# A change to a kernel

A Trainium2 kernel in Tile for eight cores. Each change is traced through the code before it is run; then its result is given, and at the end why.

## The inputs

From the reference program:

~~~python
D_MODEL = 2048
BATCH = 1
SEQ = 256
DEPTH = 1
FOX_HEADS = 8
FOX_HEAD_DIM = 128
FOX_BLOCK = 128
GDN_HEADS = 8
GDN_HEAD_DIM = 128
GDN_CONV = 4
GDN_CHUNK = 64
MLSTM_HEADS = 8
MLSTM_QK_DIM = 64
MLSTM_V_DIM = 128
MLSTM_CHUNK = 64
D_FF = 5632
FFN_CONV = 3
N_BRANCH = 3
EPS = 1e-6
FOX_W = FOX_HEADS * FOX_HEAD_DIM
GDN_W = GDN_HEADS * GDN_HEAD_DIM
MLSTM_QK_W = MLSTM_HEADS * MLSTM_QK_DIM
MLSTM_V_W = MLSTM_HEADS * MLSTM_V_DIM
IN_SPLITS = (
    ("fox_q", FOX_W), ("fox_k", FOX_W), ("fox_v", FOX_W), ("fox_f", FOX_HEADS),
    ("gdn_qkv", 3 * GDN_W), ("gdn_z", GDN_W), ("gdn_b", GDN_HEADS), ("gdn_a", GDN_HEADS),
    ("ml_q", MLSTM_QK_W), ("ml_k", MLSTM_QK_W), ("ml_v", MLSTM_V_W),
    ("ml_i", MLSTM_HEADS), ("ml_f", MLSTM_HEADS), ("ml_o", MLSTM_V_W),
    ("gate", N_BRANCH * D_MODEL),
)
D_IN = sum(w for _, w in IN_SPLITS)
kernel_name = "hybrid_fox_gdn_mlstm_convffn"
~~~

The reference program's inputs, by name, type and shape, before any split over the cores:

~~~text
x: bfloat16 [1, 256, 2048]
norm_mix_g: bfloat16 [1, 2048]
w_in: bfloat16 [1, 2048, 16424]
fox_f_bias: bfloat16 [1, 8]
gdn_conv_w: bfloat16 [1, 4, 3072]
gdn_a_log: bfloat16 [1, 8]
gdn_dt_bias: bfloat16 [1, 8]
gdn_norm_g: bfloat16 [1, 128]
ml_i_bias: bfloat16 [1, 8]
ml_f_bias: bfloat16 [1, 8]
ml_norm_g: bfloat16 [1, 128]
gate_bias: bfloat16 [1, 6144]
w_fox_proj: bfloat16 [1, 1024, 2048]
w_gdn_proj: bfloat16 [1, 1024, 2048]
w_ml_proj: bfloat16 [1, 1024, 2048]
w_out: bfloat16 [1, 2048, 2048]
norm_ffn_g: bfloat16 [1, 2048]
w_up: bfloat16 [1, 2048, 11264]
ffn_conv_w: bfloat16 [1, 3, 11264]
w_down: bfloat16 [1, 5632, 2048]
norm_final_g: bfloat16 [2048]
~~~

## The kernel

This version passes the check below.

~~~python
from concourse import mybir
import concourse.bass as bass
from concourse.masks import make_identity
BF = mybir.dt.bfloat16
F32 = mybir.dt.float32
A = mybir.AluOpType
AF = mybir.ActivationFunctionType
X = mybir.AxisListType.X
EPS = 1e-6
GROUP = [list(range(8))]
AX = ("core_a", "core_b", "hbm")
NEG = -1e30
def input_shard_spec():
    return {
        "fox_f_bias": (None, AX),
        "gdn_a_log": (None, AX),
        "gdn_dt_bias": (None, AX),
        "ml_i_bias": (None, AX),
        "ml_f_bias": (None, AX),
        "w_fox_proj": (None, None, AX),
        "w_gdn_proj": (None, None, AX),
        "w_ml_proj": (None, None, AX),
        "w_out": (None, None, AX),
        "w_down": (None, None, AX),
        "norm_ffn_g": (None, AX),
        "norm_final_g": (AX,),
    }
def kernel(tc, ins, outs):
    nc = tc.nc
    with tc.sbuf_pool(name="wt", bufs=1) as wt, tc.sbuf_pool(name="sb", bufs=1) as sb, \
            tc.sbuf_pool(name="rot", bufs=2) as rot, \
            tc.psum_pool(name="mm", bufs=3) as pmm, tc.psum_pool(name="sm", bufs=5) as psm, \
            tc.manual_schedule(engines={mybir.EngineType.PE}):
        body(tc, nc, ins, outs, wt, sb, rot, pmm, psm)
def body(tc, nc, ins, outs, wt, sb, rot, pmm, psm):
    V, S, G, T = nc.vector, nc.scalar, nc.gpsimd, nc.tensor
    pid = nc.partition_id()
    x = ins["x"][0]
    w_in = ins["w_in"][0]
    w_up = ins["w_up"][0]
    def mmp(shape=(128, 256), dt=F32):
        return pmm.tile(list(shape), dt, name="mmt", tag="mm")
    def smp(shape, dt=F32):
        return psm.tile(list(shape), dt, name="smt", tag="sm")
    def ag(dst, src, stream):
        with tc.collective(replica_groups=GROUP, shared_outs=[dst], sems=1, stream=stream) as cc:
            (recv,) = cc.sems
            nd = len(src.shape)
            names = "abcd"[: nd - 1]
            pat = "R p " + " ".join(names) + " -> S p R " + " ".join(names)
            inc = cc.remote_dma_broadcast_einops(dst, src, remote_sem=recv, repeat=pat)
            cc.wait_inc(recv, 16, acquire=[dst])
    xt = wt.tile([128, 2, 2048], BF, name="xt", tag="xt")
    for hf in range(2):
        for t in range(2):
            nc.sync.dma_start(out=xt[:, t, hf * 1024:(hf + 1) * 1024],
                              in_=x[t * 128:(t + 1) * 128, hf * 1024:(hf + 1) * 1024])
    idf = sb.tile([128, 128], F32, name="idf")
    make_identity(nc, idf[:])
    idb = sb.tile([128, 128], BF, name="idb")
    V.tensor_copy(out=idb[:], in_=idf[:])
    stg = sb.tile([64, 128], BF, name="stg")
    V.memset(stg[:], 0.0)
    sga = sb.tile([16, 128], BF, name="sga")
    dum = sb.tile([1, 1], F32, name="dum")
    V.memset(dum[:], 0.0)
    S.activation(out=dum[:], in_=dum[:], func=AF.Tanh)
    nc.scalar.dma_start(out=sga[:], in_=ins["norm_mix_g"][0].rearrange("(k p) -> k p", p=128))
    cw = ins["gdn_conv_w"][0].rearrange("j (t c) -> j t c", t=3)
    for j in range(4):
        nc.gpsimd.dma_start(out=stg[16 + 3 * j:19 + 3 * j, :], in_=cw[j, :, bass.ds(pid * 128, 128)])
    nc.gpsimd.dma_start(out=stg[28:29, :], in_=ins["gdn_norm_g"][0:1, :])
    nc.gpsimd.dma_start(out=stg[29:30, :], in_=ins["ml_norm_g"][0:1, :])
    nc.gpsimd.dma_start(out=stg[36:38, :], in_=ins["norm_ffn_g"][0].rearrange("(k p) -> k p", p=128))
    prm = sb.tile([128, 6], BF, name="prm")
    V.memset(prm[:], 0.0)
    for i, n in ((4, "ml_f_bias"), (2, "gdn_dt_bias"), (5, "gdn_a_log"), (0, "fox_f_bias"), (3, "ml_i_bias")):
        nc.gpsimd.dma_start(out=prm[:, i:i + 1], in_=ins[n][0:1, 0:1].partition_broadcast(128).rearrange("a b c -> a (b c)"))
    sgb = sb.tile([6, 128], BF, name="sgb")
    wk = w_in.rearrange("(k p) c -> p k c", p=128)
    chain = []
    def bulk(out, in_, depth=2):
        i = nc.sync.dma_start(out=out, in_=in_)
        if len(chain) >= depth:
            tc.add_manual_dep(i.ins, chain[-depth].ins.name,
                              mybir.DependencyInfo(mybir.DependencyClass.Sync, mybir.DependencyReason.DATA),
                              reason="bound the loads in flight")
        chain.append(i)
    def wload(name, parts):
        n = sum(p[1] for p in parts)
        t = wt.tile([128, 16, n], BF, name=name, tag=name)
        o = 0
        for off, w in parts:
            bulk(t[:, :, o:o + w], wk[:, :, bass.ds(pid * w + off, w)])
            o += w
        return t
    w_gk = wload("w_gk", [(3080 + 1024, 128)])
    goff = pid * 1024 + (pid + 5) // 8 * 8 + (pid + 4) // 8 * 1024 + (pid + 2) // 8 * 1040 + (pid + 1) // 8 * 16
    w_grp = [wt.tile([128, 2, 16, 256], BF, name=f"w_grp{i}", tag=f"grp{i}") for i in range(2)]
    wsa = sb.tile([128, 16, 40], BF, name="wsa")
    for i in range(4):
        bulk(w_grp[i // 2][:, i % 2], wk[:, :, bass.ds(goff + 256 * i, 256)])
        if i == 0:
            nc.sync.dma_start(out=wsa[:, :, 0:8], in_=wk[:, :, 3072:3080])
            nc.sync.dma_start(out=wsa[:, :, 8:24], in_=wk[:, :, 7176:7192])
            nc.sync.dma_start(out=wsa[:, :, 24:40], in_=wk[:, :, 9240:9256])
    w_qk = wload("w_qk", [(7192, 64), (7704, 64)])
    gb = ins["gate_bias"][0].rearrange("(b c) -> b c", b=3)
    for b in range(3):
        nc.sync.dma_start(out=sgb[2 * b:2 * b + 2, :],
                          in_=gb[b, bass.ds(pid * 256, 256)].rearrange("(j p) -> j p", p=128))
    BO = (2, 0, 1)
    w_gate = {b: wload(f"w_gate{b}", [(10280 + 2048 * b, 256)]) for b in BO}
    w_pr = {}
    for b in BO:
        n = ("w_fox_proj", "w_gdn_proj", "w_ml_proj")[b]
        t = wt.tile([128, 8, 256], BF, name=n + "_t")
        bulk(t[:], ins[n][0].rearrange("(k p) c -> p k c", p=128))
        w_pr[b] = t
    w_o = wt.tile([128, 16, 256], BF, name="w_o", tag="xt")
    for h in range(2):
        bulk(w_o[:, h * 8:h * 8 + 8, :], ins["w_out"][0][h * 1024:(h + 1) * 1024, :].rearrange("(k p) c -> p k c", p=128))
    xs = sb.tile([128, 2, 256], BF, name="xs")
    bulk(xs[:], x[:, bass.ds(pid * 256, 256)].rearrange("(t p) c -> p t c", p=128))
    wuk = w_up.rearrange("(k p) c -> p k c", p=128)
    wua = wt.tile([128, 16, 2, 256], BF, name="wua", tag="grp0")
    for kk in range(2):
        for h in range(2):
            bulk(wua[:, kk * 8:(kk + 1) * 8, h, :], wuk[:, kk * 8:(kk + 1) * 8, bass.ds(pid * 704 + 5632 * h, 256)])
    wub = [wt.tile([128, 8, 2, 448], BF, name=f"wub{kk}", tag=("grp1", "wub1")[kk]) for kk in range(2)]
    def load_wub(kk):
        for h in range(2):
            bulk(wub[kk // 2][:, kk % 2 * 4:kk % 2 * 4 + 4, h, :],
                 wuk[:, kk * 4:(kk + 1) * 4, bass.ds(pid * 704 + 5632 * h + 256, 448)])
    load_wub(0)
    load_wub(1)
    def wu(k, h, i):
        if i < 2:
            return wua[:, k, h, i * 128:(i + 1) * 128]
        return wub[k // 8][:, k % 8, h, (i - 2) * 128:(i - 1) * 128]
    fst = sb.tile([36, 128], BF, name="fst")
    V.memset(fst[:], 0.0)
    fcw = ins["ffn_conv_w"][0].rearrange("j (h c) -> j h c", h=2)
    for j in range(3):
        for h in range(2):
            r0 = (j * 2 + h) * 6
            nc.sync.dma_start(out=fst[r0:r0 + 5, :],
                                in_=fcw[j, h, bass.ds(pid * 704, 640)].rearrange("(a p) -> a p", p=128))
            nc.sync.dma_start(out=fst[r0 + 5:r0 + 6, h * 64:h * 64 + 64],
                                in_=fcw[j, h:h + 1, bass.ds(pid * 704 + 640, 64)])
    gfin = sb.tile([128, 256], BF, name="gfin")
    nc.sync.dma_start(out=gfin[:], in_=ins["norm_final_g"][:].partition_broadcast(128))
    gps0 = smp([128, 16], BF)
    T.transpose(gps0[:], sga[:], idb[0:16, 0:16])
    gmx = sb.tile([128, 16], F32, name="gmx")
    V.tensor_copy(out=gmx[:], in_=gps0[:])
    gmix = gmx[:]
    xT = wt.tile([128, 16, 256], BF, name="xT", tag="xT")
    for k2 in range(8):
        ps = pmm.tile([128, 2, 2, 128], BF, name="xps", tag="mm")
        for kk in range(2):
            for t in range(2):
                k = k2 * 2 + kk
                T.transpose(ps[:, kk, t, :], xt[:, t, k * 128:(k + 1) * 128], idb[:])
        for kk in range(2):
            k = k2 * 2 + kk
            V.tensor_scalar(out=xT[:, k, :], in0=ps[:, kk].rearrange("p a b -> p (a b)"),
                            scalar1=gmix[:, k:k + 1], scalar2=None, op0=A.mult)
    ssx = sb.tile([128, 2, 2], F32, name="ssx")
    junk = wt.tile([128, 1024], BF, name="junk", tag="ybr0")
    for hf in range(2):
        for t in range(2):
            S.activation(out=junk[:], in_=xt[:, t, hf * 1024:(hf + 1) * 1024], func=AF.Square, accum_out=ssx[:, hf, t:t + 1])
    onesf = sb.tile([128, 128], F32, name="onesf")
    V.memset(onesf[:], 1.0)
    halfn = sb.tile([128, 8], F32, name="halfn")
    V.memset(halfn[:], -0.5)
    rstd = sb.tile([128, 2], F32, name="rstd")
    V.tensor_tensor(out=rstd[:], in0=ssx[:, 0, :], in1=ssx[:, 1, :], op=A.add)
    V.tensor_scalar(out=rstd[:], in0=rstd[:], scalar1=1.0 / 2048, scalar2=EPS, op0=A.mult, op1=A.add)
    G.tensor_tensor(out=rstd[:], in0=rstd[:], in1=halfn[:, 0:2], op=A.pow)
    hrstd = sb.tile([128, 2], F32, name="hrstd")
    V.tensor_scalar(out=hrstd[:], in0=rstd[:], scalar1=0.5, scalar2=None, op0=A.mult)
    def bcast(dst, col2):
        ps = smp([128, 2, 128])
        for t in range(2):
            T.matmul(ps[:, t, :], lhsT=col2[:, t:t + 1].to_broadcast([128, 128]), rhs=idf[:], start=True, stop=True)
        V.tensor_copy(out=dst, in_=ps[:].rearrange("p a b -> p (a b)"))
    def proj_T(ps, w, c0, cn):
        for k in range(16):
            T.matmul(ps, lhsT=w[:, k, c0:c0 + cn], rhs=xT[:, k, :], start=(k == 0), stop=(k == 15))
    def proj_tok(ps, w, t, n):
        for k in range(16):
            T.matmul(ps, lhsT=xT[:, k, t * 128:(t + 1) * 128], rhs=w(k), start=(k == 0), stop=(k == 15))
    def filler():
        for h in range(8):
            ps = mmp()
            for k in range(16):
                T.matmul(ps[:], lhsT=w_grp[h // 4][:, h // 2 % 2, k, h % 2 * 128:h % 2 * 128 + 128], rhs=xT[:, k, :],
                         start=(k == 0), stop=(k == 15))
                if k == 15:
                    V.tensor_tensor(out=snd[:, h, :], in0=ps[:], in1=rb[:], op=A.mult)
                    if h == 7:
                        with tc.collective(replica_groups=GROUP, shared_outs=[rcv[:]], sems=1, stream="a2a") as cc:
                            (recv,) = cc.sems
                            cc.remote_dma_broadcast_einops(rcv[:], snd[:], remote_sem=recv, rearrange="R p S f -> S p R f")
                            cc.wait_inc(recv, 16, acquire=[rcv[:]])
                yield
        ps = mmp()
        for k in range(16):
            T.matmul(ps[:], lhsT=w_qk[:, k, :], rhs=xT[:, k, :], start=(k == 0), stop=(k == 15))
            if k == 15:
                V.tensor_tensor(out=mq[:], in0=ps[0:64, :], in1=rb[0:64, :], op=A.mult)
                V.tensor_tensor(out=mk[:], in0=ps[64:128, :], in1=rb[64:128, :], op=A.mult)
            yield
        for b in BO:
            for j in range(2):
                ps = mmp()
                for k in range(16):
                    T.matmul(ps[:], lhsT=w_gate[b][:, k, j * 128:(j + 1) * 128], rhs=xT[:, k, :], start=(k == 0), stop=(k == 15))
                    if k == 15:
                        gt = rot.tile([128, 256], F32, name="gt", tag="f256", bufs=5)
                        V.tensor_tensor(out=gt[:], in0=ps[:], in1=rb[:], op=A.mult)
                        i = b * 2 + j
                        S.activation(out=thg[:, i, :], in_=gt[:], func=AF.Tanh, scale=0.5, bias=hgb[:, i:i + 1])
                    yield
    snd = wt.tile([128, 8, 256], BF, name="snd", tag="w_gk")
    rcv = wt.tile([128, 8, 256], BF, name="rcv", tag="yall")
    mq = sb.tile([64, 256], BF, name="mq")
    mk = sb.tile([64, 256], BF, name="mk")
    thg = sb.tile([128, 6, 256], BF, name="thg")
    fl = filler()
    given = [0]
    def fill(n):
        for _ in range(n):
            if next(fl, 1) is None:
                given[0] += 1
    def fill_to(n):
        fill(max(0, n - given[0]))
    ps = mmp()
    proj_T(ps[:], w_gk, 0, 128)
    rb = sb.tile([128, 256], F32, name="rb")
    bcast(rb[:], rstd[:])
    xk = sb.tile([128, 256], BF, name="xk")
    V.tensor_tensor(out=xk[:], in0=ps[:], in1=rb[:], op=A.mult)
    pps = smp([128, 64], BF)
    T.transpose(pps[:], stg[:], idb[0:64, 0:64])
    par = sb.tile([128, 64], F32, name="par")
    V.tensor_copy(out=par[:], in_=pps[:])
    diag = sb.tile([128, 12, 128], BF, name="diag")
    def mkdiag(ti, eng):
        for j in range(ti, 12, 3):
            eng.tensor_scalar(out=diag[:, j, :], in0=idb[:], scalar1=par[:, 16 + j:17 + j], scalar2=None, op0=A.mult)
    mkdiag(1, V)
    u = {}
    def conv_silu(nm, src, ti):
        cv = smp([128, 256])
        for j in (3, 2, 1, 0):
            T.matmul(cv[:, 3 - j:256], lhsT=diag[:, j * 3 + ti, :], rhs=src[:, 0:253 + j], start=(j == 3), stop=(j == 0))
        th = rot.tile([128, 256], F32, name="th", tag="f256", bufs=5)
        S.activation(out=th[:], in_=cv[:], func=AF.Tanh, scale=0.5)
        uu = sb.tile([128, 256], BF, name="u" + nm)
        V.scalar_tensor_tensor(out=uu[:], in0=th[:], scalar=1.0, in1=cv[:], op0=A.add, op1=A.mult)
        u[nm] = uu
    def rnorm(nm):
        ssp = smp([128, 2])
        sq = rot.tile([128, 256], BF, name="sq")
        S.activation(out=sq[:], in_=u[nm][:], func=AF.Square)
        for t in range(2):
            T.matmul(ssp[:, t:t + 1], lhsT=sq[:, t * 128:(t + 1) * 128], rhs=onesb[:, 0:1], start=True, stop=True)
        rn = sb.tile([128, 2], F32, name="rn" + nm)
        V.tensor_scalar(out=rn[:], in0=ssp[:], scalar1=4 * EPS, scalar2=None, op0=A.add)
        G.tensor_tensor(out=rn[:], in0=rn[:], in1=halfn[:, 0:2], op=A.pow)
        return rn[:]
    onesb = sb.tile([128, 128], BF, name="onesb")
    V.memset(onesb[:], 1.0)
    zeros = sb.tile([128, 256], F32, name="zeros")
    V.memset(zeros[:], 0.0)
    I32 = mybir.dt.int32
    ii = sb.tile([128, 2, 128], I32, name="ii")
    G.iota(ii[:, 0, :], pattern=[[1, 128]], base=0, channel_multiplier=0)
    G.iota(ii[:, 1, :], pattern=[[0, 128]], base=0, channel_multiplier=1)
    fi = sb.tile([128, 2, 128], F32, name="fi")
    V.tensor_copy(out=fi[:], in_=ii[:])
    xr = sb.tile([128, 128], F32, name="xr")
    V.tensor_tensor(out=ii[:, 0, :], in0=ii[:, 0, :], in1=ii[:, 1, :], op=A.bitwise_xor)
    V.tensor_copy(out=xr[:], in_=ii[:, 0, :])
    up = sb.tile([128, 128], F32, name="up")
    V.tensor_tensor(out=up[:], in0=fi[:, 0, :], in1=fi[:, 1, :], op=A.is_ge)
    sup = sb.tile([128, 128], F32, name="sup")
    V.tensor_tensor(out=sup[:], in0=fi[:, 0, :], in1=fi[:, 1, :], op=A.is_gt)
    slo = sb.tile([128, 128], F32, name="slo")
    V.tensor_tensor(out=slo[:], in0=fi[:, 0, :], in1=fi[:, 1, :], op=A.is_lt)
    cmask = sb.tile([128, 128], BF, name="cmask")
    V.tensor_scalar(out=cmask[:], in0=sup[:], scalar1=NEG, scalar2=None, op0=A.mult)
    lm = sb.tile([128, 7, 128], BF, name="lm")
    gk = [sb.tile([128, 128], BF, name=f"gk{i}") for i in range(2)]
    V.memset(gk[1][:], 0.0)
    for k in range(6, -1, -1):
        g0, g1 = gk[k % 2], gk[(k + 1) % 2]
        V.scalar_tensor_tensor(out=g0[:], in0=xr[:], scalar=float(1 << k), in1=slo[:], op0=A.is_ge, op1=A.mult)
        V.tensor_tensor(out=lm[:, k, :], in0=g1[:], in1=g0[:], op=A.subtract)
    lmT0 = sb.tile([128, 128], F32, name="lmT0")
    V.scalar_tensor_tensor(out=lmT0[:], in0=xr[:], scalar=1.0, in1=sup[:], op0=A.is_equal, op1=A.mult)
    V.tensor_scalar(out=lmT0[:], in0=lmT0[:], scalar1=-1.0, scalar2=None, op0=A.mult)
    mmask = sb.tile([128, 3, 128], F32, name="mmask")
    V.tensor_scalar(out=mmask[:, 0, :], in0=up[:], scalar1=0.125, scalar2=None, op0=A.mult)
    V.memset(mmask[:, 1, :], 0.125)
    V.tensor_scalar(out=mmask[:, 2, :], in0=up[:], scalar1=0.125, scalar2=None, op0=A.mult)
    fill_to(16)
    conv_silu("k", xk, 1)
    sm = sb.tile([128, 2, 5, 8], F32, name="smg")
    for t in range(2):
        ps = smp([128, 40])
        proj_tok(ps[:], lambda k: wsa[:, k, :], t, 40)
        V.tensor_scalar(out=sm[:, t].rearrange("p a b -> p (a b)"), in0=ps[:], scalar1=rstd[:, t:t + 1], scalar2=None, op0=A.mult)
    pre = sb.tile([128, 2, 5], F32, name="pre")
    V.tensor_copy(out=pre[:].unsqueeze(3), in_=sm[:, :, :, bass.ds(pid, 1)])
    for t in range(2):
        V.tensor_tensor(out=pre[:, t, :], in0=pre[:, t, :], in1=prm[:, 0:5], op=A.add)
    sgn = sb.tile([128, 5], F32, name="sgn")
    V.memset(sgn[:], -1.0)
    V.memset(sgn[:, 1:4], 1.0)
    yy = sb.tile([128, 2, 5], F32, name="yy")
    for t in range(2):
        V.tensor_tensor(out=yy[:, t, :], in0=pre[:, t, :], in1=sgn[:], op=A.mult)
    ab = sb.tile([128, 10], F32, name="ab")
    yf = yy[:].rearrange("p a b -> p (a b)")
    V.scalar_tensor_tensor(out=ab[:], in0=yf, scalar=-1.0, in1=yf, op0=A.mult, op1=A.min)
    S.activation(out=ab[:], in_=ab[:], func=AF.Exp)
    ea = sb.tile([128, 1], F32, name="ea")
    S.activation(out=ea[:], in_=prm[:, 5:6], func=AF.Exp)
    S.activation(out=ab[:], in_=ab[:], func=AF.Ln, bias=1.0)
    sp = sb.tile([128, 2, 5], F32, name="sp")
    V.scalar_tensor_tensor(out=sp[:].rearrange("p a b -> p (a b)"), in0=yf, scalar=0.0, in1=ab[:], op0=A.max, op1=A.add)
    gg = sb.tile([128, 2], F32, name="gg")
    V.tensor_scalar(out=gg[:], in0=sp[:, :, 2], scalar1=ea[:], scalar2=-1.0, op0=A.mult, op1=A.mult)
    thb = sb.tile([128, 2], F32, name="thb")
    S.activation(out=thb[:], in_=pre[:, :, 1], func=AF.Tanh, scale=0.5)
    beta = sb.tile([128, 2], F32, name="beta")
    V.tensor_scalar(out=beta[:], in0=thb[:], scalar1=1.0, scalar2=0.5, op0=A.add, op1=A.mult)
    hbeta = sb.tile([128, 2], F32, name="hbeta")
    V.tensor_scalar(out=hbeta[:], in0=beta[:], scalar1=0.5, scalar2=None, op0=A.mult)
    fill_to(32)
    rk = rnorm("k")
    fill_to(44)
    gps = smp([128, 4])
    T.matmul(gps[:, 0:2], lhsT=up[:], rhs=gg[:], start=True, stop=True)
    T.matmul(gps[:, 2:4], lhsT=onesf[:], rhs=gg[:], start=True, stop=True)
    gam = sb.tile([128, 4], F32, name="gam")
    V.tensor_copy(out=gam[:], in_=gps[:])
    eg = sb.tile([128, 2], F32, name="eg")
    S.activation(out=eg[:], in_=gam[:, 0:2], func=AF.Exp)
    gl = sb.tile([128, 2], F32, name="gl")
    V.tensor_tensor(out=gl[:], in0=gam[:, 2:4], in1=gam[:, 0:2], op=A.subtract)
    egl = sb.tile([128, 2], F32, name="egl")
    S.activation(out=egl[:], in_=gl[:], func=AF.Exp)
    fill_to(52)
    gbc = smp([128, 2, 128])
    for t in range(2):
        T.matmul(gbc[:, t, :], lhsT=gg[:, t:t + 1].to_broadcast([128, 128]), rhs=up[:], start=True, stop=True)
    egbc = sb.tile([128, 128], F32, name="egbc")
    S.activation(out=egbc[:], in_=gbc[:, 1, :], func=AF.Exp)
    ETi = sb.tile([128, 2, 128], F32, name="ETi")
    ETs = sb.tile([128, 2, 128], F32, name="ETs")
    Es = sb.tile([128, 2, 128], F32, name="Es")
    for t in range(2):
        V.tensor_scalar(out=ETi[:, t, :], in0=gbc[:, t, :], scalar1=gam[:, t:t + 1], scalar2=0.0, op0=A.subtract, op1=A.min)
        V.tensor_scalar(out=Es[:, t, :], in0=gbc[:, t, :], scalar1=gam[:, t:t + 1], scalar2=0.0, op0=A.subtract, op1=A.max)
    S.activation(out=ETi[:], in_=ETi[:], func=AF.Exp)
    S.activation(out=Es[:], in_=Es[:], func=AF.Exp, scale=-1.0)
    for t in range(2):
        G.tensor_tensor(out=ETs[:, t, :], in0=ETi[:, t, :], in1=sup[:], op=A.mult)
        G.tensor_tensor(out=ETi[:, t, :], in0=ETi[:, t, :], in1=up[:], op=A.mult)
        G.tensor_tensor(out=Es[:, t, :], in0=Es[:, t, :], in1=slo[:], op=A.mult)
    rkb = sb.tile([128, 2], F32, name="rkb")
    V.tensor_tensor(out=rkb[:], in0=rk, in1=beta[:], op=A.mult)
    rkbg = sb.tile([128, 2], F32, name="rkbg")
    V.tensor_tensor(out=rkbg[:], in0=rkb[:], in1=eg[:], op=A.mult)
    rkg = sb.tile([128, 2], F32, name="rkg")
    V.tensor_tensor(out=rkg[:], in0=rk, in1=egl[:], op=A.mult)
    vb = sb.tile([128, 2, 128], BF, name="vb")
    kn = sb.tile([128, 2, 2, 128], BF, name="kn")
    kT = sb.tile([128, 2, 2, 128], BF, name="kT")
    kbg = sb.tile([128, 128], BF, name="kbg")
    kg = sb.tile([128, 128], BF, name="kg")
    MT = sb.tile([128, 2, 128], BF, name="MT")
    AT = sb.tile([128, 2, 128], BF, name="AT")
    TU = [None, None]
    hgb = sb.tile([128, 6], F32, name="hgb")
    gbp = smp([128, 6], BF)
    T.transpose(gbp[:], sgb[:], idb[0:6, 0:6])
    V.tensor_scalar(out=hgb[:], in0=gbp[:], scalar1=0.5, scalar2=None, op0=A.mult)
    hg2 = sb.tile([128, 2], F32, name="hg2")
    V.tensor_scalar(out=hg2[:], in0=par[:, 36:38], scalar1=0.5, scalar2=None, op0=A.mult)
    hgn = sb.tile([128, 1], F32, name="hgn")
    V.tensor_scalar(out=hgn[:], in0=par[:, 28:29], scalar1=0.5, scalar2=None, op0=A.mult)
    for c in range(2):
        kp = smp([128, 128], BF)
        T.transpose(kp[:], u["k"][:, c * 128:(c + 1) * 128], idb[:])
        V.tensor_scalar(out=kn[:, c, 0, :], in0=kp[:], scalar1=rk[:, c:c + 1], scalar2=None, op0=A.mult)
        S.activation(out=kn[:, c, 1, :], in_=kp[:], func=AF.Copy, scale=rkb[:, c:c + 1])
        if c == 0:
            S.activation(out=kg[:], in_=kp[:], func=AF.Copy, scale=rkg[:, c:c + 1])
        else:
            S.activation(out=kbg[:], in_=kp[:], func=AF.Copy, scale=rkbg[:, c:c + 1])
    fill_to(64)
    for c in range(2):
        kp2 = smp([128, 2, 128], BF)
        T.transpose(kp2[:, 0, :], kn[:, c, 0, :], idb[:])
        T.transpose(kp2[:, 1, :], kn[:, c, 1, :], idb[:])
        V.tensor_copy(out=kT[:, c], in_=kp2[:])
    fill_to(70)
    for c in range(2):
        knT, kbT = kT[:, c, 0, :], kT[:, c, 1, :]
        mp = smp([128, 2, 128])
        T.matmul(mp[:, 0, :], lhsT=knT, rhs=kbT, start=True, stop=True)
        T.matmul(mp[:, 1, :], lhsT=kbT, rhs=knT, start=True, stop=True)
        V.tensor_tensor(out=MT[:, c, :], in0=mp[:, 0, :], in1=ETs[:, c, :], op=A.mult)
        M1 = rot.tile([128, 128], F32, name="M1")
        V.tensor_tensor(out=M1[:], in0=mp[:, 1, :], in1=Es[:, c, :], op=A.mult)
        tu = rot.tile([128, 2, 128], BF, name=f"tu{c}")
        t0 = rot.tile([128, 2, 128], F32, name="t0", tag="f256", bufs=5)
        V.tensor_tensor(out=t0[:, 0, :], in0=M1[:], in1=lm[:, 0, :], op=A.mult)
        G.tensor_tensor(out=t0[:, 1, :], in0=MT[:, c, :], in1=lmT0[:], op=A.mult)
        V.tensor_tensor(out=tu[:, 0, :], in0=t0[:, 0, :], in1=idf[:], op=A.add)
        G.tensor_tensor(out=tu[:, 1, :], in0=t0[:, 1, :], in1=idf[:], op=A.add)
        TU[c] = tu
    fill(8)
    for k in range(1, 7):
        pn = [None, None]
        for c in range(2):
            p1 = smp([128, 128])
            T.matmul(p1[:], lhsT=MT[:, c, :], rhs=TU[c][:, 0, :], start=True, stop=True)
            pn[c] = rot.tile([128, 128], BF, name=f"pn{c}")
            V.tensor_tensor(out=pn[c][:], in0=p1[:], in1=lm[:, k, :], op=A.mult)
        fill(4)
        for c in range(2):
            tu = TU[c]
            nt = rot.tile([128, 2, 128], BF, name=f"tu{c}")
            if k < 6:
                p2 = smp([128, 128])
                T.matmul(p2[:], lhsT=tu[:, 1, :], rhs=idb[:], start=True, stop=False)
                T.matmul(p2[:], lhsT=tu[:, 1, :], rhs=pn[c][:], start=False, stop=True)
                S.activation(out=nt[:, 0, :], in_=p2[:], func=AF.Copy)
            p3 = smp([128, 128])
            T.matmul(p3[:], lhsT=idb[:], rhs=tu[:, 1, :], start=True, stop=False)
            T.matmul(p3[:], lhsT=pn[c][:], rhs=tu[:, 1, :], start=False, stop=True)
            V.tensor_copy(out=nt[:, 1, :], in_=p3[:])
            TU[c] = nt
        fill(4)
    TT = [TU[0][:, 1, :], TU[1][:, 1, :]]
    wp = smp([128, 128])
    T.matmul(wp[:], lhsT=kbg[:], rhs=TT[1], start=True, stop=True)
    wT = sb.tile([128, 128], BF, name="wT")
    S.activation(out=wT[:], in_=wp[:], func=AF.Copy, scale=-1.0)
    mkdiag(2, V)
    mkdiag(0, V)
    fill_to(128)
    fp = smp([128, 2])
    T.matmul(fp[:, 0:1], lhsT=up[:], rhs=sp[:, 0, 4:5], start=True, stop=True)
    T.matmul(fp[:, 1:2], lhsT=up[:], rhs=sp[:, 1, 4:5], start=True, stop=False)
    T.matmul(fp[:, 1:2], lhsT=onesf[:], rhs=sp[:, 0, 4:5], start=False, stop=True)
    nF = sb.tile([128, 2], F32, name="nF")
    V.tensor_copy(out=nF[:], in_=fp[:])
    ac = sb.tile([128, 2], F32, name="ac")
    V.tensor_tensor(out=ac[:], in0=nF[:], in1=pre[:, :, 3], op=A.add)
    fill(5)
    abp = smp([128, 2, 128])
    for t in range(2):
        T.matmul(abp[:, t, :], lhsT=ac[:, t:t + 1].to_broadcast([128, 128]), rhs=idf[:], start=True, stop=True)
    Mb = sb.tile([128, 256], F32, name="Mb")
    V.tensor_tensor_scan(out=Mb[:], data0=abp[:].rearrange("p a b -> p (a b)"), data1=zeros[:], initial=0.0, op0=A.max, op1=A.max)
    fill(5)
    mcp = smp([128, 2])
    for t in range(2):
        T.matmul(mcp[:, t:t + 1], lhsT=Mb[0:1, t * 128:(t + 1) * 128], rhs=onesf[0:1, 0:1], start=True, stop=True)
    em = sb.tile([128, 2], F32, name="em")
    V.tensor_tensor(out=em[:], in0=nF[:], in1=mcp[:], op=A.subtract)
    S.activation(out=em[:], in_=em[:], func=AF.Exp)
    WT = sb.tile([128, 384], F32, name="WT")
    V.tensor_scalar(out=WT[:, 0:256], in0=Mb[:], scalar1=ac[:, 0:1], scalar2=0.0, op0=A.subtract, op1=A.max)
    V.tensor_scalar(out=WT[:, 256:384], in0=Mb[:, 128:256], scalar1=ac[:, 1:2], scalar2=0.0, op0=A.subtract, op1=A.max)
    S.activation(out=WT[:], in_=WT[:], func=AF.Exp, scale=-1.0)
    G.tensor_tensor(out=WT[:], in0=WT[:], in1=mmask[:].rearrange("p a b -> p (a b)"), op=A.mult)
    xsp = smp([128, 2, 2, 128], BF)
    for j in range(2):
        for t in range(2):
            T.transpose(xsp[:, j, t, :], xs[:, t, j * 128:(j + 1) * 128], idb[:])
    xsT = sb.tile([128, 2, 256], F32, name="xsT")
    V.tensor_copy(out=xsT[:], in_=xsp[:].rearrange("p j t c -> p j (t c)"))
    xsg = sb.tile([128, 2, 256], F32, name="xsg")
    for j in range(2):
        G.tensor_scalar(out=xsg[:, j, :], in0=xsT[:, j, :], scalar1=par[:, 36 + j:37 + j], scalar2=None, op0=A.mult)
    fill_to(160)
    ybr = [wt.tile([128, 8, 256], BF, name=f"ybr{b}", tag=f"ybr{b}") for b in range(3)]
    ymy = [sb.tile([128, 256], BF, name=f"ymy{b}") for b in range(3)]
    def gdn():
        conv_silu("v", rcv[:, 4, :], 2)
        yield
        conv_silu("q", rcv[:, 3, :], 0)
        tz = rot.tile([128, 256], F32, name="tz", tag="f256", bufs=5)
        S.activation(out=tz[:], in_=rcv[:, 5, :], func=AF.Tanh, scale=0.5)
        zs = sb.tile([128, 256], F32, name="zs")
        V.scalar_tensor_tensor(out=zs[:], in0=tz[:], scalar=1.0, in1=rcv[:, 5, :], op0=A.add, op1=A.mult)
        yield
        vp = smp([128, 2, 128], BF)
        for c in range(2):
            T.transpose(vp[:, c, :], u["v"][:, c * 128:(c + 1) * 128], idb[:])
            S.activation(out=vb[:, c, :], in_=vp[:, c, :], func=AF.Copy, scale=hbeta[:, c:c + 1])
        yield
        vn = sb.tile([128, 2, 128], BF, name="vn")
        p = smp([128, 128])
        T.matmul(p[:], lhsT=TT[0], rhs=vb[:, 0, :], start=True, stop=True)
        V.tensor_copy(out=vn[:, 0, :], in_=p[:])
        rq = rnorm("q")
        crq = sb.tile([128, 2], F32, name="crq")
        V.tensor_scalar(out=crq[:], in0=rq, scalar1=128.0 ** -0.5, scalar2=None, op0=A.mult)
        qgT = sb.tile([128, 128], BF, name="qgT")
        G.tensor_tensor(out=qgT[:], in0=u["q"][:, 128:256], in1=egbc[:], op=A.mult)
        yield
        s1p = smp([128, 128])
        T.matmul(s1p[:], lhsT=kg[:], rhs=vn[:, 0, :], start=True, stop=True)
        s1 = sb.tile([128, 128], BF, name="s1")
        V.tensor_copy(out=s1[:], in_=s1p[:])
        ap_ = smp([128, 2, 128])
        for c in range(2):
            T.matmul(ap_[:, c, :], lhsT=kT[:, c, 0, :], rhs=u["q"][:, c * 128:(c + 1) * 128], start=True, stop=True)
        V.tensor_tensor(out=AT[:], in0=ap_[:], in1=ETi[:], op=A.mult)
        yield
        p = smp([128, 128])
        T.matmul(p[:], lhsT=TT[1], rhs=vb[:, 1, :], start=True, stop=False)
        T.matmul(p[:], lhsT=wT[:], rhs=s1[:], start=False, stop=True)
        V.tensor_copy(out=vn[:, 1, :], in_=p[:])
        yield
        y = [None, None]
        for c in range(2):
            op_ = smp([128, 128])
            if c == 1:
                T.matmul(op_[:], lhsT=qgT[:], rhs=s1[:], start=True, stop=False)
            T.matmul(op_[:], lhsT=AT[:, c, :], rhs=vn[:, c, :], start=(c == 0), stop=True)
            fin_norm(nc, sb, rot, op_, crq[:, c:c + 1], None, EPS, halfn, f"g{c}")
            y[c] = fin_norm.out
        yield
        yield
        yield
        ytp = smp([128, 2, 128], BF)
        for c in range(2):
            T.transpose(ytp[:, c, :], y[c][:], idb[:])
        V.scalar_tensor_tensor(out=ymy[1][:], in0=ytp[:].rearrange("p a b -> p (a b)"), scalar=hgn[:], in1=zs[:], op0=A.mult, op1=A.mult)
        ag(ybr[1][:], ymy[1][:], "g")
        yield
    def mlstm():
        vaug = sb.tile([128, 2, 130], BF, name="vaug")
        V.memset(vaug[:, :, 128:130], 1.0)
        tho = sb.tile([128, 2, 128], F32, name="tho")
        mvp = smp([128, 4, 128], BF)
        for t in range(2):
            T.transpose(mvp[:, t, :], rcv[:, 6, t * 128:(t + 1) * 128], idb[:])
            T.transpose(mvp[:, 2 + t, :], rcv[:, 7, t * 128:(t + 1) * 128], idb[:])
        V.tensor_copy(out=vaug[:, :, 0:128], in_=mvp[:, 0:2, :])
        S.activation(out=tho[:], in_=mvp[:, 2:4, :], func=AF.Tanh, scale=0.5)
        yield
        y = [None, None]
        for t in range(2):
            nps = smp([128, 130])
            if t == 0:
                T.matmul(nps[:], lhsT=smT[:, 0:128], rhs=vaug[:, 0, :], start=True, stop=True)
            else:
                T.matmul(nps[:], lhsT=smT[:, 128:256], rhs=vaug[:, 0, :], start=True, stop=False)
                T.matmul(nps[:], lhsT=smT[:, 256:384], rhs=vaug[:, 1, :], start=False, stop=True)
            dn = rot.tile([128, 1], F32, name="dn")
            V.scalar_tensor_tensor(out=dn[:], in0=nps[:, 128:129], scalar=-1.0, in1=em[:, t:t + 1], op0=A.mult, op1=A.max)
            V.tensor_tensor(out=dn[:], in0=nps[:, 128:129], in1=dn[:], op=A.max)
            V.reciprocal(out=dn[:], in_=dn[:])
            tt = rot.tile([128, 128], F32, name="tt")
            V.scalar_tensor_tensor(out=tt[:], in0=tho[:, t, :], scalar=1.0, in1=nps[:, 0:128], op0=A.add, op1=A.mult)
            fin_norm(nc, sb, rot, tt, dn[:], None, 4 * EPS, halfn, f"m{t}")
            y[t] = fin_norm.out
        yield
        yield
        yield
        ytp = smp([128, 2, 128], BF)
        for c in range(2):
            T.transpose(ytp[:, c, :], y[c][:], idb[:])
        V.tensor_scalar(out=ymy[2][:], in0=ytp[:].rearrange("p a b -> p (a b)"), scalar1=par[:, 29:30], scalar2=None, op0=A.mult)
        ag(ybr[2][:], ymy[2][:], "m")
        yield
    fsp = sb.tile([128, 2], F32, name="fsp")
    V.tensor_scalar(out=fsp[:], in0=sp[:, :, 0], scalar1=128.0 ** 0.5, scalar2=None, op0=A.mult)
    def fox():
        fqT, fkT = rcv[:, 0, :], rcv[:, 1, :]
        sc = 128.0 ** -0.5
        f0 = fsp[:, 0:1].to_broadcast([128, 128])
        f1 = fsp[:, 1:2].to_broadcast([128, 128])
        pT = sb.tile([128, 3, 128], BF, name="pT")
        pes = [None, None]
        for t in range(2):
            n = 128 * (t + 1)
            sp_ = smp([128, 256])
            qs = fqT[:, t * 128:(t + 1) * 128]
            T.matmul(sp_[:, 0:128], lhsT=qs, rhs=fkT[:, 0:128], start=True, stop=False)
            if t == 0:
                T.matmul(sp_[:, 0:128], lhsT=idb[:], rhs=cmask[:], start=False, stop=False)
            T.matmul(sp_[:, 0:128], lhsT=f0, rhs=up[:], start=False, stop=True)
            if t == 1:
                T.matmul(sp_[:, 128:256], lhsT=qs, rhs=fkT[:, 128:256], start=True, stop=False)
                T.matmul(sp_[:, 128:256], lhsT=idb[:], rhs=cmask[:], start=False, stop=False)
                T.matmul(sp_[:, 128:256], lhsT=f0, rhs=onesf[:], start=False, stop=False)
                T.matmul(sp_[:, 128:256], lhsT=f1, rhs=up[:], start=False, stop=True)
            mx = rot.tile([128, 1], F32, name="mx")
            V.tensor_reduce(out=mx[:], in_=sp_[:, 0:n], axis=X, op=A.max)
            V.tensor_scalar(out=mx[:], in0=mx[:], scalar1=-sc, scalar2=None, op0=A.mult)
            pe = rot.tile([128, 256], BF, name="pe")
            rs = rot.tile([128, 1], F32, name="rs")
            S.activation(out=pe[:, 0:n], in_=sp_[:, 0:n], func=AF.Exp, scale=sc, bias=mx[:], accum_out=rs[:])
            V.reciprocal(out=rs[:], in_=rs[:])
            V.tensor_scalar(out=pe[:, 0:n], in0=pe[:, 0:n], scalar1=rs[:], scalar2=None, op0=A.mult)
            pes[t] = pe
            yield
        fv = sb.tile([128, 2, 128], BF, name="fv")
        fvp = smp([128, 2, 128], BF)
        for t in range(2):
            T.transpose(fvp[:, t, :], rcv[:, 2, t * 128:(t + 1) * 128], idb[:])
        V.tensor_copy(out=fv[:], in_=fvp[:])
        yield
        pp = smp([128, 3, 128], BF)
        T.transpose(pp[:, 0, :], pes[0][:, 0:128], idb[:])
        T.transpose(pp[:, 1, :], pes[1][:, 0:128], idb[:])
        T.transpose(pp[:, 2, :], pes[1][:, 128:256], idb[:])
        V.tensor_copy(out=pT[:], in_=pp[:])
        yield
        yp = smp([128, 2, 128])
        T.matmul(yp[:, 0, :], lhsT=fv[:, 0, :], rhs=pT[:, 0, :], start=True, stop=True)
        T.matmul(yp[:, 1, :], lhsT=fv[:, 0, :], rhs=pT[:, 1, :], start=True, stop=False)
        T.matmul(yp[:, 1, :], lhsT=fv[:, 1, :], rhs=pT[:, 2, :], start=False, stop=True)
        V.tensor_copy(out=ymy[0][:], in_=yp[:].rearrange("p a b -> p (a b)"))
        ag(ybr[0][:], ymy[0][:], "f")
        yield
    qk = smp([128, 384])
    T.matmul(qk[:, 0:256], lhsT=mk[:, 0:128], rhs=mq[:], start=True, stop=True)
    T.matmul(qk[:, 256:384], lhsT=mk[:, 128:256], rhs=mq[:, 128:256], start=True, stop=True)
    smT = sb.tile([128, 384], BF, name="smT")
    V.tensor_tensor(out=smT[:], in0=qk[:], in1=WT[:], op=A.mult)
    chains = [gdn(), mlstm(), fox()]
    while chains:
        for c in list(chains):
            try:
                next(c)
            except StopIteration:
                chains.remove(c)
                continue
            fill(3)
    fill(1000)
    ysl = sb.tile([128, 2, 2, 128], BF, name="ysl")
    yall = wt.tile([128, 2, 8, 2, 128], BF, name="yall", tag="yall")
    acc = {}
    for b in BO[0:2]:
        for j in range(2):
            ps = mmp()
            for k in range(8):
                T.matmul(ps[:], lhsT=w_pr[b][:, k, j * 128:(j + 1) * 128], rhs=ybr[b][:, k, :], start=(k == 0), stop=(k == 7))
            t = rot.tile([128, 256], F32, name=f"gy{b}{j}", tag=("hp", "c0")[j], bufs=3)
            V.scalar_tensor_tensor(out=t[:], in0=thg[:, b * 2 + j, :], scalar=1.0, in1=ps[:], op0=A.add, op1=A.mult)
            if b == BO[0]:
                acc[j] = t
            else:
                t2 = rot.tile([128, 256], F32, name=f"ga{j}", tag="f256", bufs=5)
                G.tensor_tensor(out=t2[:], in0=t[:], in1=acc[j][:], op=A.add)
                acc[j] = t2
    b = BO[2]
    for t in range(2):
        ts_ = slice(t * 128, (t + 1) * 128)
        for j in range(2):
            ps = mmp((128, 128))
            for k in range(8):
                T.matmul(ps[:], lhsT=w_pr[b][:, k, j * 128:(j + 1) * 128], rhs=ybr[b][:, k, ts_], start=(k == 0), stop=(k == 7))
            gy = rot.tile([128, 128], F32, name=f"gy{b}{j}", tag="gyl", bufs=4)
            V.scalar_tensor_tensor(out=gy[:], in0=thg[:, b * 2 + j, ts_], scalar=1.0, in1=ps[:], op0=A.add, op1=A.mult)
            V.tensor_tensor(out=ysl[:, t, j, :], in0=gy[:], in1=acc[j][:, ts_], op=A.add)
        ag(yall[:, t], ysl[:, t], f"y{t}")
    x2g = sb.tile([128, 2, 2, 128], BF, name="x2g")
    x2 = sb.tile([128, 2, 256], F32, name="x2")
    ssq = smp([128, 2])
    x2a = wt.tile([128, 2, 8, 2, 128], BF, name="x2a", tag="xT")
    for t in range(2):
        ts_ = slice(t * 128, (t + 1) * 128)
        pj = []
        for j in range(2):
            ps = mmp((128, 128))
            pj.append(ps)
            for k in range(16):
                T.matmul(ps[:], lhsT=w_o[:, k, j * 128:(j + 1) * 128], rhs=yall[:, t, k // 2, k % 2, :], start=(k == 0), stop=(k == 15))
            x2i = V.scalar_tensor_tensor(out=x2g[:, t, j, :], in0=ps[:], scalar=hg2[:, j:j + 1], in1=xsg[:, j, ts_], op0=A.mult, op1=A.add)
        ag(x2a[:, t], x2g[:, t], f"x{t}")
        for j in range(2):
            V.scalar_tensor_tensor(out=x2[:, j, ts_], in0=pj[j][:], scalar=0.5, in1=xsT[:, j, ts_], op0=A.mult, op1=A.add)
    chain.append(x2i)
    chain.append(x2i)
    load_wub(2)
    load_wub(3)
    wd = []
    wdr = ins["w_down"][0].rearrange("(r f) c -> f r c", r=8)
    for i in range(6):
        n = 128 if i < 5 else 64
        if i % 2 == 0:
            wd2 = wt.tile([128, 2, 8, 256], BF, name=f"wd{i}", tag=f"w_gate{BO[i // 2]}")
        t = wd2[:, i % 2]
        bulk(t[0:n], wdr[i * 128:i * 128 + n, :, :])
        wd.append(t)
    ups = {i: pmm.tile([128, 2, 256], F32, name="upt", tag="mm") for i in range(2)}
    def up01(t):
        for i in range(2):
            for h in (1, 0):
                for k in range(16):
                    T.matmul(ups[i][:, h, t * 128:(t + 1) * 128], lhsT=wu(k, h, i), rhs=x2a[:, t, k // 2, k % 2, :],
                             start=(k == 0), stop=(k == 15))
    fps = smp([128, 36], BF)
    T.transpose(fps[:], fst[:], idb[0:36, 0:36])
    fw = sb.tile([128, 3, 2, 6], F32, name="fw")
    V.tensor_copy(out=fw[:].rearrange("p a b c -> p (a b c)"), in_=fps[:])
    up01(0)
    x2q = sb.tile([128, 2, 256], F32, name="x2q", tag="x2q")
    S.activation(out=x2q[:], in_=x2[:], func=AF.Square)
    for t in range(2):
        for j in range(2):
            T.matmul(ssq[:, t:t + 1], lhsT=x2q[:, j, t * 128:(t + 1) * 128], rhs=onesf[:, 0:1], start=(j == 0), stop=(j == 1))
    ssm = sb.tile([128, 2], F32, name="ssm")
    V.tensor_copy(out=ssm[:], in_=ssq[:])
    ssa = sb.tile([128, 8, 2], F32, name="ssa")
    ag(ssa[:], ssm[:], "ss")
    r2 = sb.tile([128, 2], F32, name="r2")
    V.tensor_reduce(out=r2[:], in_=ssa[:].rearrange("p r t -> p t r"), axis=X, op=A.add)
    V.tensor_scalar(out=r2[:], in0=r2[:], scalar1=1.0 / 2048, scalar2=EPS, op0=A.mult, op1=A.add)
    G.tensor_tensor(out=r2[:], in0=r2[:], in1=halfn[:, 0:2], op=A.pow)
    r2b = sb.tile([128, 256], F32, name="r2b")
    bcast(r2b[:], r2[:])
    up01(1)
    dacc = [psm.tile([128, 256], F32, name=f"dacc{t}", tag="sm") for t in range(2)]
    def conv(ps, taps, lo, n):
        hp = rot.tile([128, 258], F32, name="hp", tag="hp", bufs=3)
        s = slice(lo, lo + n)
        V.memset(hp[s, 0:2], 0.0)
        V.tensor_tensor(out=hp[s, 2:258], in0=ps[s, :], in1=r2b[s, :], op=A.mult)
        c0 = rot.tile([128, 256], F32, name="c0", tag="c0", bufs=3)
        S.activation(out=c0[s, :], in_=hp[s, 0:256], func=AF.Copy, scale=taps(0)[s, :])
        V.scalar_tensor_tensor(out=c0[s, :], in0=hp[s, 1:257], scalar=taps(1)[s, :], in1=c0[s, :], op0=A.mult, op1=A.add)
        V.scalar_tensor_tensor(out=c0[s, :], in0=hp[s, 2:258], scalar=taps(2)[s, :], in1=c0[s, :], op0=A.mult, op1=A.add)
        return c0
    wmx = wt.tile([128, 16, 128], BF, name="wmx", tag="w_qk")
    for h in range(2):
        for kk in range(2):
            G.tensor_copy(out=wmx[:, kk * 8:(kk + 1) * 8, h * 64:(h + 1) * 64], in_=wub[kk][:, :, h, 384:448])
    fw5 = sb.tile([128, 3], F32, name="fw5")
    V.tensor_tensor(out=fw5[:], in0=fw[:, :, 0, 5], in1=fw[:, :, 1, 5], op=A.add)
    has = {}
    def mid_ops(i, cg, cu):
        n, lo = (128, 0) if i < 5 else (64, 64)
        th = rot.tile([128, 256], F32, name="fth", tag="f256", bufs=5)
        S.activation(out=th[lo:lo + n, :], in_=cg[lo:lo + n, :], func=AF.Tanh, scale=0.5)
        sg = rot.tile([128, 256], F32, name="fsg", tag="f256", bufs=5)
        V.scalar_tensor_tensor(out=sg[0:n, :], in0=th[lo:lo + n, :], scalar=1.0, in1=cg[lo:lo + n, :], op0=A.add, op1=A.mult)
        hm = rot.tile([128, 256], BF, name="hm")
        V.scalar_tensor_tensor(out=hm[0:n, :], in0=sg[0:n, :], scalar=0.5, in1=cu[0:n, :], op0=A.mult, op1=A.mult)
        ha = wt.tile([128, 8, 256], BF, name="ha", tag=f"ybr{i % 3}")
        ag(ha[0:n], hm[0:n], "h")
        has[i] = ha
    def up(i):
        if i < 5:
            if i < 2:
                ps = ups[i]
            else:
                ps = pmm.tile([128, 2, 256], F32, name="upt", tag="mm")
                for h in (1, 0):
                    for k in range(16):
                        T.matmul(ps[:, h, :], lhsT=wu(k, h, i), rhs=x2a[:, :, k // 2, k % 2, :], start=(k == 0), stop=(k == 15))
            cc = [conv(ps[:, h, :], lambda j: fw[:, j, h, i:i + 1], 0, 128) for h in (1, 0)]
        else:
            ps = mmp()
            for k in range(16):
                T.matmul(ps[:], lhsT=wmx[:, k, :], rhs=x2a[:, :, k // 2, k % 2, :], start=(k == 0), stop=(k == 15))
            cc = [conv(ps[:], lambda j: fw5[:, j:j + 1], 0, 128)] * 2
        mid_ops(i, cc[0], cc[1])
    def down(i, t):
        n = 128 if i < 5 else 64
        for r in range(8):
            T.matmul(dacc[t][:], lhsT=has[i][0:n, r, t * 128:(t + 1) * 128], rhs=wd[i][0:n, r, :],
                     start=(i == 0 and r == 0), stop=(i == 5 and r == 7))
        if i == 0:
            for j in range(2):
                T.matmul(dacc[t][:, j * 128:(j + 1) * 128], lhsT=x2[:, j, t * 128:(t + 1) * 128], rhs=idf[:], start=False, stop=False)
    up(0)
    up(1)
    up(2)
    up(3)
    for i in (0, 1):
        for t in range(2):
            down(i, t)
    up(4)
    down(2, 0)
    down(2, 1)
    up(5)
    down(3, 0)
    down(3, 1)
    down(4, 0)
    down(4, 1)
    ot = wt.tile([128, 2, 8, 256], BF, name="ot", tag="yall")
    for t in range(2):
        down(5, t)
        fm32 = sb.tile([128, 129], F32, name=f"fm{t}")
        fa = wt.tile([128, 8, 129], F32, name=f"fa{t}", tag=("xt", "xT")[t])
        jk = rot.tile([128, 256], F32, name="jk", tag="f256", bufs=5)
        S.activation(out=jk[:], in_=dacc[t][:], func=AF.Square, accum_out=fm32[:, 128:129])
        V.tensor_tensor(out=fm32[:, 0:128].bitcast(BF), in0=dacc[t][:], in1=gfin[:], op=A.mult)
        ag(fa[:], fm32[:], f"fin{t}")
        r3 = sb.tile([128, 2], F32, name=f"r3{t}")
        V.tensor_reduce(out=r3[:, 0:1], in_=fa[:, :, 128:129].rearrange("p r t -> p t r"), axis=X, op=A.add)
        V.tensor_scalar(out=r3[:, 0:1], in0=r3[:, 0:1], scalar1=1.0 / 2048, scalar2=EPS, op0=A.mult, op1=A.add)
        G.tensor_tensor(out=r3[:, 1:2], in0=r3[:, 0:1], in1=halfn[:, 0:1], op=A.pow)
        for q in range(2):
            src = fa[:, q * 4:q * 4 + 4, 0:128].bitcast(BF)
            if q == 0:
                V.tensor_scalar(out=ot[:, t, 0:4], in0=src, scalar1=r3[:, 1:2], scalar2=None, op0=A.mult)
            else:
                S.activation(out=ot[:, t, 4:8], in_=src, func=AF.Copy, scale=r3[:, 1:2])
            (nc.sync, nc.scalar)[q].dma_start(out=outs[0][0, t * 128:(t + 1) * 128, q * 1024:(q + 1) * 1024],
                                              in_=ot[:, t, q * 4:q * 4 + 4].rearrange("p r c -> p (r c)"))
def fin_norm(nc, sb, rot, src, c, zs, eps, halfn, nm):
    V, S, G = nc.vector, nc.scalar, nc.gpsimd
    jk = rot.tile([128, 128], F32, name="nj")
    ss = sb.tile([128, 2], F32, name="ss" + nm)
    S.activation(out=jk[:], in_=src[:], func=AF.Square, accum_out=ss[:, 0:1])
    V.tensor_scalar(out=ss[:, 1:2], in0=ss[:, 0:1], scalar1=c, scalar2=c, op0=A.mult, op1=A.mult)
    V.tensor_scalar(out=ss[:, 1:2], in0=ss[:, 1:2], scalar1=1.0 / 128, scalar2=eps, op0=A.mult, op1=A.add)
    G.tensor_tensor(out=ss[:, 1:2], in0=ss[:, 1:2], in1=halfn[:, 0:1], op=A.pow)
    V.tensor_tensor(out=ss[:, 0:1], in0=ss[:, 1:2], in1=c, op=A.mult)
    y = rot.tile([128, 128], BF, name="ny" + nm[0])
    if zs is None:
        V.tensor_scalar(out=y[:], in0=src[:], scalar1=ss[:, 0:1], scalar2=None, op0=A.mult)
    else:
        V.scalar_tensor_tensor(out=y[:], in0=src[:], scalar=ss[:, 0:1], in1=zs, op0=A.mult, op1=A.mult)
    fin_norm.out = y
~~~

## The check

Each version is built for the chip and then run in the instruction-level simulator with its race detector on. The run must end, and the outputs must be finite and agree with the reference within bounds. A version can fail by a data race, a semaphore race, a deadlock, NaN or inf, wrong values, a read of memory that it has not written, or a refusal by the build. The simulator fills memory that was never written with NaN and refuses most reads of bytes that still belong to an earlier tile. Tile gives a tile its slot at its first write; tiles of one tag take their slots in the order in which the code first writes them, while other ready work may be reordered; a deadlock over slots is found when the kernel is built.

## Change 1, to the kernel above

~~~diff
--- before.py
+++ after.py
@@ -67,11 +67,7 @@
     S.activation(out=dum[:], in_=dum[:], func=AF.Tanh)
     nc.scalar.dma_start(out=sga[:], in_=ins["norm_mix_g"][0].rearrange("(k p) -> k p", p=128))
     cw = ins["gdn_conv_w"][0].rearrange("j (t c) -> j t c", t=3)
-    for j in range(4):
-        nc.gpsimd.dma_start(out=stg[16 + 3 * j:19 + 3 * j, :], in_=cw[j, :, bass.ds(pid * 128, 128)])
-    nc.gpsimd.dma_start(out=stg[28:29, :], in_=ins["gdn_norm_g"][0:1, :])
-    nc.gpsimd.dma_start(out=stg[29:30, :], in_=ins["ml_norm_g"][0:1, :])
-    nc.gpsimd.dma_start(out=stg[36:38, :], in_=ins["norm_ffn_g"][0].rearrange("(k p) -> k p", p=128))
+    nc.scalar.dma_start(out=stg[16:28, :].rearrange("(j t) c -> j t c", j=4), in_=cw[:, :, bass.ds(pid * 128, 128)])
     prm = sb.tile([128, 6], BF, name="prm")
     V.memset(prm[:], 0.0)
     for i, n in ((4, "ml_f_bias"), (2, "gdn_dt_bias"), (5, "gdn_a_log"), (0, "fox_f_bias"), (3, "ml_i_bias")):
@@ -101,6 +97,9 @@
     for i in range(4):
         bulk(w_grp[i // 2][:, i % 2], wk[:, :, bass.ds(goff + 256 * i, 256)])
         if i == 0:
+            nc.sync.dma_start(out=stg[28:29, :], in_=ins["gdn_norm_g"][0:1, :])
+            nc.sync.dma_start(out=stg[29:30, :], in_=ins["ml_norm_g"][0:1, :])
+            nc.sync.dma_start(out=stg[36:38, :], in_=ins["norm_ffn_g"][0].rearrange("(k p) -> k p", p=128))
             nc.sync.dma_start(out=wsa[:, :, 0:8], in_=wk[:, :, 3072:3080])
             nc.sync.dma_start(out=wsa[:, :, 8:24], in_=wk[:, :, 7176:7192])
             nc.sync.dma_start(out=wsa[:, :, 24:40], in_=wk[:, :, 9240:9256])
@@ -167,7 +166,7 @@
             V.tensor_scalar(out=xT[:, k, :], in0=ps[:, kk].rearrange("p a b -> p (a b)"),
                             scalar1=gmix[:, k:k + 1], scalar2=None, op0=A.mult)
     ssx = sb.tile([128, 2, 2], F32, name="ssx")
-    junk = wt.tile([128, 1024], BF, name="junk", tag="ybr0")
+    junk = wt.tile([128, 1024], BF, name="junk", tag="w_gate1")
     for hf in range(2):
         for t in range(2):
             S.activation(out=junk[:], in_=xt[:, t, hf * 1024:(hf + 1) * 1024], func=AF.Square, accum_out=ssx[:, hf, t:t + 1])
@@ -733,9 +732,9 @@
     V.tensor_reduce(out=r2[:], in_=ssa[:].rearrange("p r t -> p t r"), axis=X, op=A.add)
     V.tensor_scalar(out=r2[:], in0=r2[:], scalar1=1.0 / 2048, scalar2=EPS, op0=A.mult, op1=A.add)
     G.tensor_tensor(out=r2[:], in0=r2[:], in1=halfn[:, 0:2], op=A.pow)
+    up01(1)
     r2b = sb.tile([128, 256], F32, name="r2b")
     bcast(r2b[:], r2[:])
-    up01(1)
     dacc = [psm.tile([128, 256], F32, name=f"dacc{t}", tag="sm") for t in range(2)]
     def conv(ps, taps, lo, n):
         hp = rot.tile([128, 258], F32, name="hp", tag="hp", bufs=3)
~~~

### Trace

1. Hunks in order.
   - Four gpsimd loads of `cw` into `stg` rows 16-27 become one scalar-queue load through `stg[16:28, :].rearrange("(j t) c -> j t c", j=4)`. The three gpsimd loads of rows 28, 29 and 36-37 are removed.
   - Those three return on the sync queue after the first group load.
   - `junk` moves from tag `ybr0` to tag `w_gate1` in pool `wt` (bufs=1).
   - `up01(1)` moves in front of `r2b` and `bcast`.

2. Conv-weight load. The destination is 4 x 3 x 128, with steps of 3 rows, 1 row and 1 element. The source `cw[:, :, bass.ds(pid * 128, 128)]` has the same 4 x 3 x 128 shape, so the counts agree. Does a second dimension that steps whole partitions work? The Trainium skill's DMA page says that an SBUF-side pattern whose non-leading dimension steps partitions builds and runs but mis-addresses: the partition comes from dim 0 only. By that reading, t=1 and t=2 would land past the row of partitions 16, 19, 22 and 25, leaving rows 17, 18 and so on at the zeros of `V.memset(stg[:], 0.0)`. Then `diag` for ti=1 and ti=2 would be wrong. This stays open.

3. Moved `stg` rows. The memset of `stg` precedes all loads in code, and the reader `T.transpose(pps[:], stg[:], idb[0:64, 0:64])` comes later, so Tile's dependencies cover both sides. Rows 28, 29 and 36-37 keep their names and shapes. On the sync queue they follow the second bulk load (`w_gk` is the first). With depth 2 the first bounded load is the third, and it waits only on `w_gk`'s. Nothing here waits on a later reader of `stg`.

4. `junk` in tag `w_gate1`. Does another tile carry that tag? `wload` allocates `wt.tile([128, 16, n], BF, name=name, tag=name)`, and `w_gate = {b: wload(f"w_gate{b}", ...) for b in BO}` with BO = (2, 0, 1) makes a tile tagged `w_gate1` for b=1. Its first write is the `bulk` inside `wload`, which the code issues well before the `S.activation(out=junk[:], ...)` calls. One slot exists. Size is no obstacle: 16 x 256 x 2 = 8192 bytes against 1024 x 2 = 2048. The order of first writes in this tag is therefore the `w_gate1` load, then `junk`, then `wd4` (`f"w_gate{BO[i // 2]}"`, i=4).

5. When is the load's slot released? After its last reader, the `filler` matmuls with `lhsT=w_gate[b][:, k, ...]`. Counting yields: 8 heads x 16 = 128, `w_qk` to 144, b=2 to 176, b=0 to 208, b=1 from 208 to 240. These are consumed by `fill` calls late in the code.

6. What do those matmuls need? PE is under `manual_schedule`, so its instructions keep code order. Ahead of the first filler stand `proj_T(ps[:], w_gk, 0, 128)` and `bcast(rb[:], rstd[:])`, whose matmul takes `col2[:, t:t + 1]`, that is `rstd`. `rstd` is the sum of `ssx[:, 0, :]` and `ssx[:, 1, :]`, and `ssx` is the `accum_out` of the very activations that write `junk`.

7. Could anything break the ring? `junk` waits for the release of `w_gate1`'s weights; the release waits for filler matmuls 208-239; those stand behind `bcast` on PE; `bcast` waits for `rstd`, `ssx` and the `junk` activations. Taking the slot for `junk` first would break it, but first writes of one tag follow code order. Under the old tag `ybr0` the later `ybr[0]` came after `junk`, so no such ring existed. Even setting PE order aside, the `mm` pool's three slots are evacuated by `V.tensor_tensor(... in1=rb[:])`, which needs the same `rstd`. The cycle is closed on every schedule.

8. `up01(1)` before `bcast`. It writes the t=1 columns of `ups[0]` and `ups[1]`, already held in `mm`, and reads `x2a[:, 1]`, gathered before. `bcast` uses an `sm` tile and `r2`. The first reader of `r2b` is `conv`, later in code. Neither group shares a PSUM tile with the other, so this swap is order only.

9. Weighing. The slot ring of steps 4-7 is certain and is found while the kernel is built. The forecast is a deadlock over the `w_gate1` slot.

Verdict before the run: it deadlocks (chance of passing: 2 in 100).

### Result

The version deadlocked.

~~~text
concourse.bass_interp.DeadlockException: Deadlock detected!
Tile yall_1230 (needed by I-1333, InstRemoteDMABroadcastHostgenTriggerAnt from kernel.py::46) is waiting for a slot of tag 'yall' (without tag= or offset=, a tile's tag is its name) of pool 'wt' (bufs=1); all of that tag's slots are held by rcv_289.
Tile x2a_1340 (needed by I-1378, InstRemoteDMABroadcastHostgenTriggerAnt from kernel.py::46) is waiting for a slot of tag 'xT' of pool 'wt' (bufs=1); all of that tag's slots are held by xT_215.
Tile junk_273 (needed by I-274, InstActivation from kernel.py::172) is waiting for a slot of tag 'w_gate1' of pool 'wt' (bufs=1); all of that tag's slots are held by w_gate1_171.
Tile w_o_179 (needed by I-180, InstDMACopy from kernel.py::79) is waiting for a slot of tag 'xt' of pool 'wt' (bufs=1); all of that tag's slots are held by xt_118.
If the tiles on a line above must be live at the same time, raise bufs= for their tag or give some of them another tag.
Core 0, ins I-183, InstDMACopy from kernel.py::79 deadlocked waiting for instruction I-180, InstDMACopy from kernel.py::79 to complete in instruction I-183
Core 0, ins I-185, InstDMACopy from kernel.py::79 deadlocked waiting for instruction I-181, InstDMACopy from kernel.py::79 to complete in instruction I-185
Core 0, ins I-191, InstDMACopy from kernel.py::79 deadlocked waiting for instruction I-187, InstDMACopy from kernels/tile_own_5a20f
~~~

## Trying a fix

Steps 4 to 7 found it: junk_273, needed by I-274, waits for tag 'w_gate1', held by w_gate1_171. A tag without a later-read earlier tile, ybr0, cures it. Step 2's partition-stepping load is mended too, as four scalar-queue loads.

~~~diff
--- before.py
+++ after.py
@@ -68,5 +68,6 @@
     nc.scalar.dma_start(out=sga[:], in_=ins["norm_mix_g"][0].rearrange("(k p) -> k p", p=128))
     cw = ins["gdn_conv_w"][0].rearrange("j (t c) -> j t c", t=3)
-    nc.scalar.dma_start(out=stg[16:28, :].rearrange("(j t) c -> j t c", j=4), in_=cw[:, :, bass.ds(pid * 128, 128)])
+    for j in range(4):
+        nc.scalar.dma_start(out=stg[16 + 3 * j:19 + 3 * j, :], in_=cw[j, :, bass.ds(pid * 128, 128)])
     prm = sb.tile([128, 6], BF, name="prm")
     V.memset(prm[:], 0.0)
@@ -167,5 +168,5 @@
                             scalar1=gmix[:, k:k + 1], scalar2=None, op0=A.mult)
     ssx = sb.tile([128, 2, 2], F32, name="ssx")
-    junk = wt.tile([128, 1024], BF, name="junk", tag="w_gate1")
+    junk = wt.tile([128, 1024], BF, name="junk", tag="ybr0")
     for hf in range(2):
         for t in range(2):
~~~

With `junk` first in tag `ybr0`, its activations wait for no filler matmul, so `rstd`, `bcast` and the releases of `xt`, `xT` and `rcv` can follow. The four loads step partitions in dim 0 only. The moved sync loads and the `up01(1)` swap remain; they use separate tiles and complete accumulation groups. The small risk left is a fault in their new timing that the deadlock hid. Chance of passing: 93 in 100.

The patched version passed the check.

The pass confirms that the slot ring is gone; the patched version was not run on a chip. The patch cures the fault: `junk` is first written in `ybr0` before `ybr[0]`. It gives up the move of `junk` to another tag and the single conv-weight load, but keeps the scalar queue, the sync loads and the swap. Tag `wub1`, first written in `load_wub(2)`, looks by the code like another place, but no run tried it. No run tested the split load alone.

## Why change 1 failed

Pool `wt` has bufs=1, and tiles of one tag are first written in code order, so a tile waits for the last reader of the one before it. That wait can end only if this reader needs nothing that the waiting tile's writers produce. Before the change `junk` was the first tile of `ybr0`, and `ybr[0]` was first written long after the Square activations, so those activations had no earlier reader to wait for.

The trace in hindsight. Steps 4 to 7 decided it. Recounted, 240 yields and 2048 against 8192 bytes stand.

Step 2's mis-addressing doubt is not settled: the deadlock was found while the kernel was built, so the single load was never run. The patched version does not have that pattern, as it loads these `stg` rows with one DMA per `j`. Step 8's swap stays in the patched version, which passed.

To carry over. When a scratch tile is moved to another tag of a bufs=1 pool, list that tag's tiles in order of first write and check that no use of an earlier holder waits, through data, slots or the fixed order of an engine, on what the scratch's instruction produces.
